# A change to a kernel

A Trainium2 kernel in raw Bass. Each change is traced through the code before it is run; then its result is given, and at the end why.

## The inputs

From the reference program:

~~~python
D_MODEL = 1024
BATCH = 1
SEQ = 1024
DEPTH = 1
CHUNK = 64
N_MIXERS = 2
D_FF = 2816
N_Q_HEADS = 16
N_KV_HEADS = 4
HEAD_DIM = 64
GQA_GROUP = N_Q_HEADS // N_KV_HEADS
Q_DIM = N_Q_HEADS * HEAD_DIM
KV_DIM = N_KV_HEADS * HEAD_DIM
QKV_DIM = Q_DIM + 2 * KV_DIM
WINDOW = 128
WINDOW_CHUNKS = WINDOW // CHUNK
N_PREV_CHUNKS = WINDOW_CHUNKS - 1
KEY_SPAN = WINDOW_CHUNKS * CHUNK
EXPAND = 2
D_INNER = EXPAND * D_MODEL
SSM_HEAD_DIM = 64
SSM_HEADS = D_INNER // SSM_HEAD_DIM
SSM_GROUPS = 8
HEADS_PER_GROUP = SSM_HEADS // SSM_GROUPS
D_STATE = 128
CONV_WIDTH = 4
CONV_DIM = D_INNER + 2 * SSM_GROUPS * D_STATE
IN_PROJ_DIM = D_INNER + CONV_DIM + SSM_HEADS
DT_MIN = 0.001
DT_MAX = 0.1
NORM_EPS = 1e-6
kernel_name = "hybrid_swa_sink_mamba2_macaron"
_drawn_inputs = setup_inputs
def setup_inputs(seed: int = 0) -> dict:
    key = jax.random.key(seed)
    ks = iter(jax.random.split(key, 40))
    n_attn = (DEPTH + N_MIXERS - 1) // N_MIXERS
    n_ssm = (DEPTH + N_MIXERS - 2) // N_MIXERS
    f32 = jnp.float32
    def nrm(shape, fan_in):
        return jax.random.normal(next(ks), shape, f32) * fan_in ** -0.5
    def gain(shape):
        return 1.0 + 0.02 * jax.random.normal(next(ks), shape, f32)
    def small(shape, s=0.01):
        return s * jax.random.normal(next(ks), shape, f32)
    x = jax.random.normal(next(ks), (BATCH, SEQ, D_MODEL), f32)
    u = jax.random.uniform(next(ks), (n_ssm, SSM_HEADS), f32)
    dt0 = jnp.exp(u * (math.log(DT_MAX) - math.log(DT_MIN)) + math.log(DT_MIN))
    dt_bias = dt0 + jnp.log(-jnp.expm1(-dt0))
    a_log = jnp.log(jax.random.uniform(next(ks), (n_ssm, SSM_HEADS), f32, 1.0, 16.0))
    return {
        "x": x,
        "ffn1_norm": gain((DEPTH, D_MODEL)),
        "ffn1_w_gate": nrm((DEPTH, D_MODEL, D_FF), D_MODEL),
        "ffn1_w_up": nrm((DEPTH, D_MODEL, D_FF), D_MODEL),
        "ffn1_w_down": nrm((DEPTH, D_FF, D_MODEL), D_FF),
        "mix_norm": gain((DEPTH, D_MODEL)),
        "ffn2_norm": gain((DEPTH, D_MODEL)),
        "ffn2_w_gate": nrm((DEPTH, D_MODEL, D_FF), D_MODEL),
        "ffn2_w_up": nrm((DEPTH, D_MODEL, D_FF), D_MODEL),
        "ffn2_w_down": nrm((DEPTH, D_FF, D_MODEL), D_FF),
        "attn_w_qkv": nrm((n_attn, D_MODEL, QKV_DIM), D_MODEL),
        "attn_b_qkv": small((n_attn, QKV_DIM)),
        "attn_sinks": small((n_attn, N_Q_HEADS), 0.5),
        "attn_w_o": nrm((n_attn, Q_DIM, D_MODEL), Q_DIM),
        "attn_b_o": small((n_attn, D_MODEL)),
        "ssm_w_in": nrm((n_ssm, D_MODEL, IN_PROJ_DIM), D_MODEL),
        "ssm_conv_w": nrm((n_ssm, CONV_WIDTH, CONV_DIM), CONV_WIDTH),
        "ssm_conv_b": small((n_ssm, CONV_DIM)),
        "ssm_dt_bias": dt_bias,
        "ssm_a_log": a_log,
        "ssm_d": gain((n_ssm, SSM_HEADS)),
        "ssm_norm": gain((n_ssm, D_INNER)),
        "ssm_w_out": nrm((n_ssm, D_INNER, D_MODEL), D_INNER),
        "final_norm": gain((D_MODEL,)),
    }
def setup_inputs(seed=0):
    import zlib
    import numpy as np
    out = dict(_drawn_inputs(seed))
    spreads = {}
    factors = {'ffn1_norm': 6.908,
     'mix_norm': 8.0,
     'ffn2_norm': 21.663,
     'attn_b_qkv': 5.3,
     'attn_sinks': 8.0,
     'attn_b_o': 46.32,
     'final_norm': 8.441}
    for name, (base, spread) in spreads.items():
        noise = np.random.default_rng([zlib.crc32(name.encode()), seed]).standard_normal(out[name].shape)
        drawn = base * np.exp(spread * noise) if base else spread * noise
        out[name] = __import__('jax').numpy.asarray(drawn.astype(out[name].dtype))
    for name, factor in factors.items():
        out[name] = (out[name] * factor).astype(out[name].dtype)
    return out
~~~

## The kernel

This version passes the check below. Parts that the changes do not touch are left out, as marked.

~~~python
from contextlib import ExitStack
import concourse.bass as bass
from concourse import mybir
P = 128
T, D, F = 1024, 1024, 2816
TT, KD = T // P, D // P
HALF = 512
GROUP = 2 * P
GROUPS = F // GROUP
HEADS, KV_HEADS, DH, CHUNK = 16, 4, 64, 64
KV_DIM = KV_HEADS * DH
EPS = 1e-6
RING = 4
TURN_LAG = 3
F32, F32R = mybir.dt.float32, mybir.dt.float32r
ALU, ACT, AX = mybir.AluOpType, mybir.ActivationFunctionType, mybir.AxisListType
DOWN_UNITS = 2 * TT
QKV_UNITS = 4 + 10
O_UNITS = 32
R_FFN1 = 0
R_QKV = R_FFN1 + GROUPS * DOWN_UNITS
R_O = R_QKV + 2 * QKV_UNITS
R_FFN2 = R_O + 2 * O_UNITS
S_FFN1 = 0
S_QKV = S_FFN1 + 6 * GROUPS
S_O = S_QKV + 24
S_FFN2 = S_O + 16
U_FFN1, U_FFN2 = 0, 4 * GROUPS
N_FFN1, N_MIX, N_FFN2, N_FINAL = 0, TT, 2 * TT, 3 * TT
QKV_TILES = [("v", 0, 0), ("v", 1, 0)] + [t for i in range(2)
                                          for t in [("k", i, 0)] + [("q", i, e) for e in range(4)]]
QKV_SLOT = [1, 3, 5]
Q_SLOT = {(0, 0): 4, (0, 1): 0, (1, 0): 2, (1, 1): 4}
SPLIT_AHEAD = [[16], [17], [18], [19, 20], [21], [22], [23], []]
def o_slots(group):
    if group % 2 == 0:
        return 1, 3
    return (0, 5) if group < 4 else (4, 5)
def turn_bank(m):
    return 4 + 2 * (m % 2) if m < N_FFN1 + TT else 2
def qkv_done(n):
    half, j = divmod(n, 12)
    return R_QKV + half * QKV_UNITS + (4 if j < 2 else 4 + j - 1)
def trunk(nc, x, ffn1_norm, ffn1_w_gate, ffn1_w_up, ffn1_w_down, mix_norm, ffn2_norm,
# ... lines 45 to 53 left out
    def sb(name, region, shape, dt=F32, skip=0):
        return nc.alloc_sbuf_tensor_at(name, shape, dt, offset=place[region] + skip)
    x_res = sb("x_res", "x", [P, TT, D])
    hT = sb("hT", "hT", [P, 2, KD, T], F32R)
    w = sb("w", "w", [P, 6, 2, KD * P], F32R)
    w_k = w[:, :, :, :].rearrange("p s v (k c) -> p s v k c", k=KD)
    stage_g = sb("stage_g", "stage_g", [P, KD, GROUP])
    stage_u = sb("stage_u", "stage_u", [P, KD, GROUP])
# ... lines 62 to 68 left out
    norm_w = sb("norm_w", "norm_w", [P, D])
# ... lines 70 to 83 left out
    TOP, NEG_MAX, SINK_ARG, SINK_EXP, SUM = range(5)
# ... lines 85 to 92 left out
    with ctx:
        def sem(name):
            return ctx.enter_context(nc.semaphore(name))
        def bank(name):
            return ctx.enter_context(nc.psum_tensor(name, [P, HALF], F32))
        banks = [bank(f"bank{n}") for n in range(8)]
        x_loaded = [sem(f"x_loaded{t}") for t in range(TT)]
        norm_w_loaded = sem("norm_w_loaded")
        bias_loaded = sem("bias_loaded")
        first_loaded = sem("first_loaded")
# ... lines 103 to 110 left out
        hi_done = sem("hi_done")
        split_done = sem("split_done")
        gate_up_done = sem("gate_up_done")
        gate_up_free = sem("gate_up_free")
        silu_done = sem("silu_done")
        a_hi_done = sem("a_hi_done")
        a_ready = sem("a_ready")
        ring_full = sem("ring_full")
        ring_free = sem("ring_free")
        square_done = sem("square_done")
        var_done = sem("var_done")
        root_done = sem("root_done")
        rstd_done = sem("rstd_done")
        weighted = sem("weighted")
        hn_done = sem("hn_done")
        turned = sem("turned")
        hT_hi_done = sem("hT_hi_done")
        hT_ready = sem("hT_ready")
        dve_step = sem("dve_step")
        b_o_added = sem("b_o_added")
        v_shifted = sem("v_shifted")
        v_zeroed = sem("v_zeroed")
        scores_done = sem("scores_done")
        max_done = sem("max_done")
        exp_done = sem("exp_done")
        probs_zeroed = sem("probs_zeroed")
        inv_done = sem("inv_done")
        probs_ready = sem("probs_ready")
        probs_turned = sem("probs_turned")
        probs_T_hi_done = sem("probs_T_hi_done")
        probs_T_ready = sem("probs_T_ready")
# ... lines 142 to 152 left out
        def _(sp):
            def row_of(vector):
                return vector.rearrange("(o n) -> o n", o=1).broadcast_to([P, D])
            def load_norm(vector, norms_before):
                if norms_before:
                    sp.wait_ge(weighted, norms_before)
                sp.dma_start(norm_w[:, :], row_of(vector)).then_inc(norm_w_loaded, 16)
            def load_gate_up(gate, up, column):
                sp.dma_start(stage_g[:, :, :], gate[:, bass.ds(column, GROUP)].rearrange("(k p) c -> p k c", p=P)
                             ).then_inc(gate_up_loaded, 16)
                sp.dma_start(stage_u[:, :, :], up[:, bass.ds(column, GROUP)].rearrange("(k p) c -> p k c", p=P)
                             ).then_inc(gate_up_loaded, 16)
            def load_down(down, row):
                sp.dma_start(stage_d[:, :, :], down[bass.ds(row, GROUP), :].rearrange("(f p) n -> p f n", p=P)
                             ).then_inc(down_loaded, 16)
            def load_groups(gate, up, down, s0):
                with sp.Fori(0, GROUPS - 1) as i:
                    sp.wait_ge(split_done, i * 6 + (s0 + 4))
                    load_gate_up(gate, up, i * GROUP + GROUP)
                    sp.wait_ge(split_done, i * 6 + (s0 + 6))
                    load_down(down, i * GROUP + GROUP)
            def load_x(t):
                sp.dma_start(x_res[:, t, :], x[t * P:(t + 1) * P, :]).then_inc(x_loaded[t], 16)
            def load_first(f):
                for weights, stage in ((ffn1_w_gate, stage_g), (ffn1_w_up, stage_u)):
                    sp.dma_start(stage[:, :, f * P:(f + 1) * P],
                                 weights[:, f * P:(f + 1) * P].rearrange("(k p) c -> p k c", p=P)
                                 ).then_inc(first_loaded if f == 0 else gate_up_loaded, 16)
            load_x(0)
            load_norm(ffn1_norm, 0)
# ... lines 183 to 195 left out
            with nc.allow_non_contiguous_dma(reason="a few hundred words of biases and sinks"):
                for s in range(2):
                    for i in range(2):
                        sp.dma_start(q_bias[64 * s:64 * s + 64, i, :], bq[s][:, i, :]).then_inc(bias_loaded, 16)
                    sp.dma_start(sink_raw[64 * s:64 * s + 64, :, :, :],
                                 sk[:, s].broadcast_to([64, 2, 2, 2])).then_inc(bias_loaded, 16)
                sp.dma_start(k_bias[:, :], bk).then_inc(bias_loaded, 16)
            sp.dma_start(v_bias[:, :], bv.broadcast_to([P, KV_DIM])).then_inc(bias_loaded, 16)
            load_groups(ffn1_w_gate, ffn1_w_up, ffn1_w_down, S_FFN1)
            load_norm(mix_norm, N_MIX)
            def load_qkv(n):
                sp.wait_ge(split_done, S_QKV - 2 if n < 2 else S_QKV + n - 1)
                kind, i, e = QKV_TILES[n % 12]
                dst = stage_qkv[:, n % 2]
                if kind == "q":
                    for s in range(2):
                        sp.dma_start(dst[:, :, 64 * s:64 * s + 64], wq_view[i, s, e]).then_inc(qkv_loaded[n % 2], 16)
                else:
                    sp.dma_start(dst, (wk_view if kind == "k" else wv_view)[i]).then_inc(qkv_loaded[n % 2], 16)
            def load_wo(m):
                sp.wait_ge(split_done, S_QKV if m < 2 else S_O + m - 1)
                i, e = divmod(m % 8, 4)
                for s in range(2):
                    sp.dma_start(stage_d[64 * s:64 * s + 64, m % 2, :], wo_view[i, s, e]).then_inc(wo_loaded[m % 2], 16)
            for n in range(2):
                load_qkv(n)
            for m in range(2):
                load_wo(m)
            sp.wait_ge(a_ready, U_FFN2)
            sp.dma_start(b_o_row[:, :], row_of(b_o)).then_inc(b_o_loaded, 16)
            for n in range(2, 24):
                load_qkv(n)
            load_norm(ffn2_norm, N_FFN2)
            for m in range(2, 16):
                load_wo(m)
            sp.wait_ge(scores_done, 32)
            load_gate_up(ffn2_w_gate, ffn2_w_up, 0)
            sp.wait_ge(split_done, S_FFN2)
            load_down(ffn2_w_down, 0)
            load_groups(ffn2_w_gate, ffn2_w_up, ffn2_w_down, S_FFN2)
            load_norm(final_norm, N_FINAL)
            for t in range(TT):
                sp.wait_ge(hn_done, N_FINAL + t + 1)
                sp.dma_start(out[t * P:(t + 1) * P, :], hn[:, t % 4, :]).then_inc(stored[t % 4], 16)
            for s in range(4):
                sp.wait_ge(stored[s], 16 * TT // 4)
        @block.gpsimd
        def _(pool):
            pool.memset(ident[:, :], 0.0).then_inc(ident_ready, 1)
            pool.wait_ge(ident_ready, 1)
            pool.affine_select(out=ident[:, :], in_=ident[:, :], compare_op=ALU.not_equal, fill=1.0,
                               base=0, pattern=[[-1, P]], channel_multiplier=1).then_inc(ident_ready, 1)
            def weigh(m):
                t = m % TT
                pool.wait_ge(norm_w_loaded, 16 * (m // TT + 1))
                if 4 <= m < N_FINAL + 4:
                    pool.wait_ge(turned, m - 3)
                pool.tensor_tensor(hn[:, m % 4, :], x_res[:, t, :], norm_w[:, :], ALU.mult).then_inc(weighted, 1)
            for t in range(TT):
                pool.wait_ge(x_loaded[t], 16)
                weigh(N_FFN1 + t)
            for t in range(TT):
                pool.wait_ge(ring_free, RING + R_QKV - 2 * (TT - 1 - t))
                weigh(N_MIX + t)
            pool.wait_ge(b_o_loaded, 16)
            for t in range(TT):
                pool.wait_ge(square_done, N_MIX + t + 1)
                pool.tensor_tensor(x_res[:, t, :], x_res[:, t, :], b_o_row[:, :], ALU.add).then_inc(b_o_added, 1)
            pool.wait_ge(ring_full, R_QKV)
            pool.memset(v_at[0:64, 0, :], 0.0).then_inc(v_zeroed, 1)
            for b in range(32):
                pool.wait_ge(inv_done, b + 1)
                if b in (0, 1, 8, 9):
                    pool.memset(probs[:, b % 4, 0:2, 0:CHUNK], 0.0).then_inc(probs_zeroed, 1)
                    pool.wait_ge(probs_zeroed, b + 1 if b < 8 else b - 5)
                pool.tensor_tensor(probs[:, b % 4], probs[:, b % 4],
                                   soft_inv[:, b % 4, :].rearrange("p (j o) -> p j o", o=1).broadcast_to([P, 4, P]),
                                   ALU.mult).then_inc(probs_ready, 1)
            pool.wait_ge(probs_turned, 32)
            for t in range(4):
                pool.wait_ge(ring_free, RING + R_O + O_UNITS)
                if t == 2:
                    pool.wait_ge(pv_done, 32)
                weigh(N_FFN2 + t)
            for t in range(4, TT):
                pool.wait_ge(ring_free, RING + R_FFN2 - 2 * (TT - 1 - t))
                weigh(N_FFN2 + t)
            for t in range(TT - 2):
                pool.wait_ge(ring_free, RING + R_FFN2 + GROUPS * DOWN_UNITS - 2 * (TT - 1 - t))
                if t >= 4:
                    pool.wait_ge(stored[t % 4], 16)
                weigh(N_FINAL + t)
        @block.tensor
        def _(pe):
            def three_passes(psum, parts, first, last):
                mm = None
                for n, ((w_hi, w_lo), (m_hi, m_lo)) in enumerate(parts):
                    for v, (lhs, rhs) in enumerate(((w_hi, m_hi), (w_hi, m_lo), (w_lo, m_hi))):
                        mm = pe.matmul(psum, lhs, rhs, start=(first and n == 0 and v == 0),
                                       stop=(last and n == len(parts) - 1 and v == 2))
                return mm
            def columns(slot, half, ks):
                return [((w_k[:, slot, 0, k, :], w_k[:, slot, 1, k, :]),
                         (hT[:, 0, k, half * HALF:(half + 1) * HALF], hT[:, 1, k, half * HALF:(half + 1) * HALF]))
                        for k in ks]
            def gate_up(f, half):
                three_passes(banks[2 * half][:, :], columns(f, half, range(KD)), True, True)
                return three_passes(banks[2 * half + 1][:, :], columns(2 + f, half, range(KD)), True, True)
            def turn(m):
                if m in (N_FFN1, N_MIX):
                    pe.wait_ge(ident_ready, 2) if m == N_FFN1 else pe.wait_ge(gate_up_free, 2 + U_FFN2)
                if m == N_FFN2:
                    pe.wait_ge(o_ready, 32)
                if m > N_FFN1 + TT:
                    pe.wait_ge(hT_ready, m)
                elif m >= 2:
                    pe.wait_ge(hT_ready, m - 1)
                pe.wait_ge(hn_done, m + 1)
                for k in range(KD):
                    mm = pe.transpose(banks[turn_bank(m) + k // 4][:, (k % 4) * P:(k % 4 + 1) * P],
                                      hn[:, m % 4, k * P:(k + 1) * P], ident[:, :])
                mm.then_inc(turned, 1)
            def first_gate_up(u0, s0, m0, turns):
                pe.wait_ge(hT_ready, m0 + 4)
                pe.wait_ge(gate_up_free, u0 + 1)
                for n in range(KD):
                    side, k = divmod(2 * n, KD)
                    if n in turns:
                        turn(m0 + turns[n])
                    if k == 0:
                        pe.wait_ge(split_done, s0 + 1 + side)
                    mm = three_passes(banks[side][:, :], columns(2 * side, 0, (k, k + 1)), k == 0, k + 2 == KD)
                mm.then_inc(gate_up_done, 1)
            def gate_up_unit(u0, s0, i, f, half, next_group=0):
                n = i * 4 + (u0 + 4 * next_group + 2 * f + half)
                pe.wait_ge(split_done, i * 6 + (s0 + 6 * next_group + 2 * f + 2))
                pe.wait_ge(gate_up_free, n + 1)
                gate_up(f, half).then_inc(gate_up_done, 1)
            def down_unit(r0, u0, s0, i, t, dh):
                d = 2 * t + dh
                if d == 0:
                    pe.wait_ge(split_done, i * 6 + (s0 + 6))
                if dh == 0 and t % 4 == 0:
                    pe.wait_ge(a_ready, i * 4 + (u0 + 3 + t // 4))
                pe.wait_ge(ring_free, i * DOWN_UNITS + (r0 + d + 1))
                three_passes(banks[4 + (r0 + d) % RING][:, :],
                             [((a_T[:, 0, f, t * P:(t + 1) * P], a_T[:, 1, f, t * P:(t + 1) * P]),
                               (w[:, 4 + f, 0, dh * HALF:(dh + 1) * HALF], w[:, 4 + f, 1, dh * HALF:(dh + 1) * HALF]))
                              for f in range(2)], True, True).then_inc(ring_full, 1)
            def swiglu(r0, u0, s0, m_next):
                with pe.Fori(0, GROUPS - 1) as i:
                    gate_up_unit(u0, s0, i, 0, 1)
                    gate_up_unit(u0, s0, i, 1, 0)
                    gate_up_unit(u0, s0, i, 1, 1)
                    for t in range(TT):
                        for dh in range(2):
                            down_unit(r0, u0, s0, i, t, dh)
                    gate_up_unit(u0, s0, i, 0, 0, next_group=1)
                i = GROUPS - 1
                gate_up_unit(u0, s0, i, 0, 1)
                gate_up_unit(u0, s0, i, 1, 0)
                gate_up_unit(u0, s0, i, 1, 1)
                for t in range(TT):
                    for dh in range(2):
                        down_unit(r0, u0, s0, i, t, dh)
                    if m_next is not None and t >= TURN_LAG:
                        turn(m_next + t - TURN_LAG)
            for t in range(4):
                turn(N_FFN1 + t)
            first_gate_up(U_FFN1, S_FFN1, N_FFN1, {1: 4, 3: 5, 5: 6, 6: 7})
            pe.wait_ge(hT_ready, N_FFN1 + TT)
            swiglu(R_FFN1, U_FFN1, S_FFN1, N_MIX)
            def v_unit(half, j):
                r = R_QKV + half * QKV_UNITS + j
                if j == 0:
                    pe.wait_ge(hT_ready, N_MIX + 4 * half + 4)
                    pe.wait_ge(split_done, S_QKV + 12 * half + 2)
                pe.wait_ge(ring_free, r + 1)
                t = 4 * half + j
                slots = slice(QKV_SLOT[0], QKV_SLOT[1] + 1, QKV_SLOT[1] - QKV_SLOT[0])
                three_passes(banks[4 + r % RING][:, 0:KV_DIM],
                             [((hT[:, 0, k, t * P:(t + 1) * P], hT[:, 1, k, t * P:(t + 1) * P]),
                               (w_k[:, slots, 0, k, :], w_k[:, slots, 1, k, :]))
                              for k in range(KD)], True, True).then_inc(ring_full, 1)
            def qk_unit(half, j, part=None):
                r = R_QKV + half * QKV_UNITS + j + 2
                if part != 1:
                    pe.wait_ge(split_done, S_QKV + 12 * half + j + 1)
                    pe.wait_ge(ring_free, r + 1)
                ks = range(KD) if part is None else range(4 * part, 4 * part + 4)
                mm = three_passes(banks[4 + r % RING][:, :], columns(QKV_SLOT[j % 3], half, ks),
                                  part != 1, part != 0)
                if part != 0:
                    mm.then_inc(ring_full, 1)
            def o_unit(half, n):
                g, rest = divmod(n, 8)
# ... lines 392 to 394 left out
                if rest == 0:
                    pe.wait_ge(split_done, S_O + 2 * (4 * half + g) + 2)
                pe.wait_ge(o_ready, 16 * half + 8 * (g // 2) + 2 * j + 2)
                pe.wait_ge(ring_free, r + 1)
# ... lines 399 to 403 left out
            def scores(u):
                half, i, j = u // 8, u % 8 // 4, u % 4
                pe.wait_ge(ring_free, RING + R_QKV + half * QKV_UNITS + (9 if i == 0 else 14))
                if u >= 1:
                    pe.wait_ge(exp_done, 2 * u)
                for s in range(2):
                    rows = slice(64 * s, 64 * s + 64)
                    for cc in range(2):
                        c = 2 * (4 * half + j) + cc
                        for pair in range(2):
# ... lines 414 to 419 left out
                            else:
                                mm = pe.matmul(banks[s][:, col:col + P], lhs,
                                               k_T[rows, i, 64 * (c - 1):64 * (c + 1)], start=True, stop=True)
                    mm.then_inc(scores_done, 1)
            def turn_probs(u):
                for s in range(2):
                    b = 2 * u + s
                    pe.wait_ge(probs_ready, b + 1)
                    if b >= 2:
                        pe.wait_ge(o_ready, b - 1)
                    else:
                        pe.wait_ge(hT_ready, N_MIX + TT)
                    for block_ in range(4):
                        mm = pe.transpose(banks[2 + s][:, block_ * P:(block_ + 1) * P], probs[:, b % 4, block_, :], ident[:, :])
                    mm.then_inc(probs_turned, 1)
            def times_v(u):
                pe.wait_ge(v_split_done, u + 1)
                for s in range(2):
                    pe.wait_ge(probs_T_ready, 2 * u + s + 1)
                    for cc in range(2):
                        cols = slice(cc * 256, (cc + 1) * 256)
                        mm = three_passes(banks[2 + s][:, cols],
                                          [((v_split[:, 0, cc, :], v_split[:, 1, cc, :]),
                                            (probs_T_hi[:, s, cols], probs_T_lo[:, s, cols]))], True, True)
                    mm.then_inc(pv_done, 1)
            for j in range(4):
                v_unit(0, j)
                if j < TURN_LAG:
                    turn(N_MIX + TT - TURN_LAG + j)
            for j in range(2, 12):
                qk_unit(0, j)
            pe.wait_ge(hT_ready, N_MIX + TT)
            for j in range(4):
                v_unit(1, j)
# ... lines 454 to 486 left out
            first_gate_up(U_FFN2, S_FFN2, N_FFN2, {2: 5, 4: 6, 6: 7})
            pe.wait_ge(hT_ready, N_FFN2 + TT)
            swiglu(R_FFN2, U_FFN2, S_FFN2, None)
        @block.scalar
        def _(act):
            def hi_of(stage, slot_view):
                act.activation(slot_view, stage, ACT.Copy).then_inc(hi_done, 1)
            def hi_gate_up(f):
                hi_of(stage_g[:, :, f * P:(f + 1) * P], w_k[:, f, 0])
                hi_of(stage_u[:, :, f * P:(f + 1) * P], w_k[:, 2 + f, 0])
            def hi_down():
                for f in range(2):
                    hi_of(stage_d[:, f, :], w[:, 4 + f, 0, :])
            def square(m):
                if m >= 4:
                    act.wait_ge(rstd_done, m - 3)
                if m >= 1:
                    act.wait_ge(square_done, m)
                act.activation(junk[:, :], x_res[:, m % TT, :], ACT.Square,
                               accum_out=stat[:, SS, m % 4:m % 4 + 1]).then_inc(square_done, 1)
            def root(m, tiles=1):
                act.wait_ge(var_done, m + tiles)
                act.activation(stat[:, R0, m % 4:m % 4 + tiles], stat[:, RVAR, m % 4:m % 4 + tiles],
                               ACT.Sqrt).then_inc(root_done, tiles)
            def scale(m):
                act.wait_ge(rstd_done, m + 1)
                act.wait_ge(weighted, m + 1)
                act.activation(hn[:, m % 4, :], hn[:, m % 4, :], ACT.Copy,
                               scale=stat[:, RSTD, m % 4:m % 4 + 1]).then_inc(hn_done, 1)
            def norm_back(m):
                t = m % TT
                act.wait_ge(turned, m + 1)
                for q in range(2):
                    act.activation(hT[:, 0, 4 * q:4 * q + 4, t * P:(t + 1) * P],
                                   banks[turn_bank(m) + q][:, :].rearrange("p (k c) -> p k c", k=4), ACT.Copy
                                   ).then_inc(hT_hi_done, 1)
            def hidden(u0, i, f, half):
                n = i * 4 + (u0 + 2 * f + half)
                act.wait_ge(gate_up_done, n + 1)
                act.wait_ge(gate_up_free, n + 1)
                act.activation(silu_g[:, half, :], banks[2 * half][:, :], ACT.Silu).then_inc(silu_done, 1)
                act.wait_ge(gate_up_free, n + 3)
                act.activation(a_T[:, 0, f, half * HALF:(half + 1) * HALF], a_full[:, half, :], ACT.Copy
                               ).then_inc(a_hi_done, 1)
            def swiglu(r0, u0, l0):
                with act.Fori(0, GROUPS - 1) as i:
                    hidden(u0, i, 0, 0)
                    hidden(u0, i, 0, 1)
                    act.wait_ge(gate_up_loaded, i * 32 + 32 * (l0 + 2))
                    hi_gate_up(0)
                    hidden(u0, i, 1, 0)
                    hidden(u0, i, 1, 1)
                    hi_gate_up(1)
                    act.wait_ge(down_loaded, i * 16 + 16 * (l0 + 2))
                    act.wait_ge(ring_full, i * DOWN_UNITS + (r0 + DOWN_UNITS))
                    hi_down()
                for f in range(2):
                    for half in range(2):
                        hidden(u0, GROUPS - 1, f, half)
            act.wait_ge(ring_free, RING)
            act.activation(stat[:, R0, 0:1], stat[:, RSTD, 0:1], ACT.Sqrt)
            for t in range(TT):
                act.wait_ge(x_loaded[t], 16)
                square(N_FFN1 + t)
                if t in (2, 3, 6, 7):
                    norm_back(N_FFN1 + t - 2)
                root(N_FFN1 + t)
                if t == 3:
                    act.wait_ge(first_loaded, 32)
                    hi_of(stage_g[:, :, 0:P], w_k[:, 0, 0])
                    norm_back(N_FFN1 + 2)
                    norm_back(N_FFN1 + 3)
                    hi_of(stage_u[:, :, 0:P], w_k[:, 2, 0])
            norm_back(N_FFN1 + TT - 2)
            act.wait_ge(gate_up_loaded, 32)
            hi_of(stage_g[:, :, P:2 * P], w_k[:, 1, 0])
            norm_back(N_FFN1 + TT - 1)
            hi_of(stage_u[:, :, P:2 * P], w_k[:, 3, 0])
            act.wait_ge(down_loaded, 16)
            hi_down()
            swiglu(R_FFN1, U_FFN1, 0)
            loads = [0, 0]
            def hi_qkv(n):
                loads[n % 2] += 32 if QKV_TILES[n % 12][0] == "q" else 16
                act.wait_ge(qkv_loaded[n % 2], loads[n % 2])
                if n < 3:
                    act.wait_ge(ring_full, R_QKV) if n == 2 else act.wait_ge(gate_up_done, U_FFN2)
                else:
                    act.wait_ge(ring_full, qkv_done(n - 3))
                hi_of(stage_qkv[:, n % 2], w_k[:, QKV_SLOT[n % 3], 0])
            for n in range(2):
                hi_qkv(n)
            for t in range(TT):
                if t >= 1:
                    root(N_MIX + t - 1)
                if t >= TURN_LAG:
                    norm_back(N_MIX + t - TURN_LAG)
# ... lines 584 to 593 left out
            def shift_v(half):
                for t in range(4 * half, 4 * half + 4):
                    act.wait_ge(ring_free, RING + R_QKV + half * QKV_UNITS + t % 4 + 1)
                    act.activation(v_at[64:128, 2 * t, :], v_at[0:64, 2 * t + 1, :], ACT.Copy).then_inc(v_shifted, 1)
                    if t < TT - 1:
                        act.activation(v_at[0:64, 2 * t + 2, :], v_at[64:128, 2 * t + 1, :], ACT.Copy
                                       ).then_inc(v_shifted, 1)
# ... lines 601 to 621 left out
            def take_probs(u):
                for s in range(2):
                    b = 2 * u + s
                    act.wait_ge(probs_turned, b + 1)
                    if b >= 2:
                        act.wait_ge(pv_done, b - 1)
                    else:
                        act.wait_ge(b_o_added, TT)
                    act.activation(probs_T_hi[:, s, :], banks[2 + s][:, :], ACT.Copy).then_inc(probs_T_hi_done, 1)
            def v_hi(u):
                half, i, j = u // 8, u % 8 // 4, u % 4
                t = 4 * half + j
                act.wait_ge(v_shifted, 2 * t + 1)
                if u == 0:
                    act.wait_ge(v_zeroed, 1)
                    act.wait_ge(turned, N_MIX + TT)
                else:
                    act.wait_ge(pv_done, 2 * u)
                act.activation(v_split[:, 0, :, :], v_at[:, 2 * t:2 * t + 2, i * P:(i + 1) * P], ACT.Copy
                               ).then_inc(v_hi_done, 1)
            def take_outputs(u):
                half, i, j = u // 8, u % 8 // 4, u % 4
                t = 4 * half + j
                for s in range(2):
                    b = 2 * u + s
                    rows = slice(64 * s, 64 * s + 64)
                    act.wait_ge(pv_done, b + 1)
                    act.activation(
                        hT[rows, 0, 4 * i:4 * i + 4, t * P:(t + 1) * P].rearrange("p e (c q) -> p e c q", c=2),
                        banks[2 + s][rows, :].rearrange("p (c e q) -> p e c q", c=2, e=4), ACT.Copy
                    ).then_inc(o_hi_done, 1)
            def hi_wo(m):
# ... lines 654 to 658 left out
                elif g == 1:
                    act.wait_ge(scores_done, 16) if slot == 0 else act.wait_ge(ring_full, qkv_done(23))
                elif slot == 4 and g == 5:
                    act.wait_ge(scores_done, 32)
# ... lines 663 to 711 left out
            for t in range(4, TT):
# ... lines 713 to 718 left out
                if t > 4:
                    scale(N_FFN2 + t - 1)
            root(N_FFN2 + TT - 1)
            norm_back(N_FFN2 + 5)
            scale(N_FFN2 + TT - 1)
            norm_back(N_FFN2 + 6)
            norm_back(N_FFN2 + 7)
            act.wait_ge(ring_full, R_O + 8 * 7)
            hi_gate_up(1)
            act.wait_ge(down_loaded, 16 * (GROUPS + 1))
            act.wait_ge(ring_full, R_FFN2)
            hi_down()
            swiglu(R_FFN2, U_FFN2, GROUPS)
            for t in range(TT):
                if t >= 1:
                    root(N_FINAL + t - 1)
                act.wait_ge(ring_free, RING + R_FFN2 + GROUPS * DOWN_UNITS - 2 * (TT - 1 - t))
                square(N_FINAL + t)
                if 1 <= t < TT - 1:
                    scale(N_FINAL + t - 1)
            root(N_FINAL + TT - 1)
        @block.vector
        def _(dve):
            steps = [0]
            def step(ins):
                steps[0] += 1
                ins.then_inc(dve_step, 1)
                dve.wait_ge(dve_step, steps[0])
            def lo_of(n, stage, hi, lo):
                dve.wait_ge(hi_done, n + 1)
                dve.tensor_tensor(lo, stage, hi.bitcast(F32), ALU.subtract).then_inc(split_done, 1)
            def lo_gate_up(n, f):
                lo_of(n, stage_g[:, :, f * P:(f + 1) * P], w_k[:, f, 0], w_k[:, f, 1])
                lo_of(n + 1, stage_u[:, :, f * P:(f + 1) * P], w_k[:, 2 + f, 0], w_k[:, 2 + f, 1])
            def lo_down(n):
                for f in range(2):
                    lo_of(n + f, stage_d[:, f, :], w[:, 4 + f, 0, :], w[:, 4 + f, 1, :])
            def variance(m, tiles=1):
                c = slice(m % 4, m % 4 + tiles)
                dve.wait_ge(square_done, m + tiles)
                step(dve.tensor_scalar(stat[:, VAR, c], stat[:, SS, c], 1.0 / D, EPS, ALU.mult, ALU.add))
                dve.reciprocal(stat[:, RVAR, c], stat[:, VAR, c]).then_inc(var_done, tiles)
            def rstd(m, tiles=1):
                c = slice(m % 4, m % 4 + tiles)
                dve.wait_ge(root_done, m + tiles)
                if tiles == 1:
                    step(dve.scalar_tensor_tensor(out=stat[:, CORR, c], in0=stat[:, R0, c], scalar=stat[:, R0, c],
                                                  in1=stat[:, VAR, c], op0=ALU.mult, op1=ALU.mult))
                else:
                    step(dve.tensor_tensor(stat[:, CORR, c], stat[:, R0, c], stat[:, R0, c], ALU.mult))
                    step(dve.tensor_tensor(stat[:, CORR, c], stat[:, CORR, c], stat[:, VAR, c], ALU.mult))
                step(dve.tensor_scalar(stat[:, CORR, c], stat[:, CORR, c], -0.5, 1.5, ALU.mult, ALU.add))
                dve.tensor_tensor(stat[:, RSTD, c], stat[:, R0, c], stat[:, CORR, c], ALU.mult).then_inc(rstd_done, tiles)
            def scale(m):
                dve.wait_ge(rstd_done, m + 1)
                dve.wait_ge(weighted, m + 1)
                dve.tensor_scalar(hn[:, m % 4, :], hn[:, m % 4, :], stat[:, RSTD, m % 4:m % 4 + 1], None,
                                  ALU.mult).then_inc(hn_done, 1)
            def finish(m):
                t = m % TT
                dve.wait_ge(rstd_done, m + 1)
                dve.wait_ge(norm_w_loaded, 16 * (m // TT + 1))
                if t >= 4:
                    dve.wait_ge(stored[m % 4], 16 * (t // 4))
                dve.scalar_tensor_tensor(out=hn[:, m % 4, :], in0=x_res[:, t, :], scalar=stat[:, RSTD, m % 4:m % 4 + 1],
                                         in1=norm_w[:, :], op0=ALU.mult, op1=ALU.mult).then_inc(hn_done, 1)
            def norm_back(m):
                t = m % TT
                for q in range(2):
                    dve.wait_ge(hT_hi_done, 2 * m + q + 1)
                    ins = dve.tensor_tensor(hT[:, 1, 4 * q:4 * q + 4, t * P:(t + 1) * P],
                                            banks[turn_bank(m) + q][:, :].rearrange("p (k c) -> p k c", k=4),
                                            hT[:, 0, 4 * q:4 * q + 4, t * P:(t + 1) * P].bitcast(F32), ALU.subtract)
                ins.then_inc(hT_ready, 1)
            def hidden(u0, i, f, half):
                n = i * 4 + (u0 + 2 * f + half)
                dve.wait_ge(silu_done, n + 1)
                dve.tensor_tensor(a_full[:, half, :], silu_g[:, half, :], banks[2 * half + 1][:, :], ALU.mult
                                  ).then_inc(gate_up_free, 1)
                dve.wait_ge(a_hi_done, n + 1)
                cols = slice(half * HALF, (half + 1) * HALF)
                dve.tensor_tensor(a_T[:, 1, f, cols], a_full[:, half, :], a_T[:, 0, f, cols].bitcast(F32),
                                  ALU.subtract).then_inc(a_ready, 1)
            def add_to_x(r, bank_, t, dh, factor):
                dve.wait_ge(ring_full, r + 1)
                cols = x_res[:, t, dh * HALF:(dh + 1) * HALF]
                dve.scalar_tensor_tensor(out=cols, in0=banks[4 + bank_][:, :], scalar=factor, in1=cols,
                                         op0=ALU.mult, op1=ALU.add).then_inc(ring_free, 1)
            def add_down(r0, i, t):
                for dh in range(2):
                    add_to_x(i * DOWN_UNITS + (r0 + 2 * t + dh), (r0 + 2 * t + dh) % RING, t, dh, 0.5)
            def swiglu(r0, u0, s0):
                with dve.Fori(0, GROUPS - 1) as i:
                    hidden(u0, i, 0, 0)
                    hidden(u0, i, 0, 1)
                    lo_gate_up(i * 6 + (s0 + 6), 0)
                    hidden(u0, i, 1, 0)
                    hidden(u0, i, 1, 1)
                    add_down(r0, i, 0)
                    add_down(r0, i, 1)
                    lo_gate_up(i * 6 + (s0 + 8), 1)
                    for t in range(2, TT):
                        add_down(r0, i, t)
                    lo_down(i * 6 + (s0 + 10))
                for f in range(2):
                    for half in range(2):
                        hidden(u0, GROUPS - 1, f, half)
            dve.memset(stat[:, RSTD, 0:1], 1.0).then_inc(ring_free, RING)
            dve.memset(stat[:, RSTD, 1:2], 1.0).then_inc(gate_up_free, 2)
            for t in range(TT):
                variance(N_FFN1 + t)
                if t in (2, 3, 6, 7):
                    norm_back(N_FFN1 + t - 2)
                rstd(N_FFN1 + t)
                scale(N_FFN1 + t)
                if t == 3:
                    lo_of(S_FFN1, stage_g[:, :, 0:P], w_k[:, 0, 0], w_k[:, 0, 1])
                    norm_back(N_FFN1 + 2)
                    norm_back(N_FFN1 + 3)
                    lo_of(S_FFN1 + 1, stage_u[:, :, 0:P], w_k[:, 2, 0], w_k[:, 2, 1])
            norm_back(N_FFN1 + TT - 2)
            lo_of(S_FFN1 + 2, stage_g[:, :, P:2 * P], w_k[:, 1, 0], w_k[:, 1, 1])
            norm_back(N_FFN1 + TT - 1)
            lo_of(S_FFN1 + 3, stage_u[:, :, P:2 * P], w_k[:, 3, 0], w_k[:, 3, 1])
            lo_down(S_FFN1 + 4)
            dve.wait_ge(bias_loaded, 8 * 16)
            for cc in range(2):
                dve.tensor_scalar(neg_sink[:, :, :, 2 * cc:2 * cc + 2], sink_raw[:, :, :, :], -1.0, None, ALU.mult
                                  ).then_inc(sink_ready, 1)
            swiglu(R_FFN1, U_FFN1, S_FFN1)
            def lo_qkv(n):
                lo_of(S_QKV + n, stage_qkv[:, n % 2], w_k[:, QKV_SLOT[n % 3], 0], w_k[:, QKV_SLOT[n % 3], 1])
            def take_v(half, j):
                r = R_QKV + half * QKV_UNITS + j
                dve.wait_ge(ring_full, r + 1)
                dve.tensor_tensor(v_at[:, 2 * (4 * half + j) + 1, :], banks[4 + r % RING][:, 0:KV_DIM],
                                  v_bias[:, :], ALU.add).then_inc(ring_free, 1)
            def take_qk(half, j):
                r = R_QKV + half * QKV_UNITS + j + 2
                kind, i, e = QKV_TILES[j]
                dve.wait_ge(ring_full, r + 1)
                src = banks[4 + r % RING][:, :]
                if kind == "k":
                    ins = dve.tensor_scalar(k_T[:, i, half * HALF:(half + 1) * HALF], src, k_bias[:, i:i + 1], None,
                                            ALU.add)
                else:
                    ins = dve.tensor_scalar(q_T[half, i][:, :, e, :], src.rearrange("p (c q) -> p c q", q=CHUNK), q_bias[:, i, e:e + 1], DH ** -0.5,
                                            ALU.add, ALU.mult)
                ins.then_inc(ring_free, 1)
# ... lines 868 to 891 left out
            def maxima(u):
                half, i, j = u // 8, u % 8 // 4, u % 4
                for s in range(2):
                    b = 2 * u + s
                    dve.wait_ge(scores_done, b + 1)
                    step(dve.tensor_reduce(soft[:, TOP, b % 4, :], banks[s][:, :].rearrange("p (j k) -> p j k", j=4),
                                           AX.X, ALU.max, negate=True))
                    step(dve.tensor_tensor(soft[:, NEG_MAX, b % 4, :], soft[:, TOP, b % 4, :], neg_sink[:, i, s, :],
                                           ALU.min))
                    dve.tensor_tensor(soft[:, SINK_ARG, b % 4, :], soft[:, NEG_MAX, b % 4, :], neg_sink[:, i, s, :],
                                      ALU.subtract).then_inc(max_done, 1)
            def inverses(u):
                for s in range(2):
                    b = 2 * u + s
                    dve.wait_ge(exp_done, b + 1)
                    step(dve.tensor_tensor(soft[:, SUM, b % 4, :], soft[:, SUM, b % 4, :], soft[:, SINK_EXP, b % 4, :],
                                           ALU.add))
                    dve.reciprocal(soft_inv[:, b % 4, :], soft[:, SUM, b % 4, :]).then_inc(inv_done, 1)
            def v_lo(u):
                half, i, j = u // 8, u % 8 // 4, u % 4
                t = 4 * half + j
                dve.wait_ge(v_hi_done, u + 1)
                dve.tensor_tensor(v_split[:, 1, :, :], v_at[:, 2 * t:2 * t + 2, i * P:(i + 1) * P],
                                  v_split[:, 0, :, :].bitcast(F32), ALU.subtract).then_inc(v_split_done, 1)
            def take_probs(u):
                for s in range(2):
                    dve.wait_ge(probs_T_hi_done, 2 * u + s + 1)
                    dve.tensor_tensor(probs_T_lo[:, s, :], banks[2 + s][:, :], probs_T_hi[:, s, :].bitcast(F32),
                                      ALU.subtract).then_inc(probs_T_ready, 1)
            def take_outputs(u):
                half, i, j = u // 8, u % 8 // 4, u % 4
                t = 4 * half + j
                for s in range(2):
                    b = 2 * u + s
                    rows = slice(64 * s, 64 * s + 64)
                    dve.wait_ge(o_hi_done, b + 1)
                    def heads(v):
                        return hT[rows, v, 4 * i:4 * i + 4, t * P:(t + 1) * P].rearrange("p e (c q) -> p e c q", c=2)
                    dve.tensor_tensor(heads(1), banks[2 + s][rows, :].rearrange("p (c e q) -> p e c q", c=2, e=4),
                                      heads(0).bitcast(F32), ALU.subtract).then_inc(o_ready, 1)
            def lo_wo(m):
                slot = o_slots(m // 2)[m % 2]
                lo_of(S_O + m, stage_d[:, m % 2, :], w[:, slot, 0, :], w[:, slot, 1, :])
            def add_o(half, n):
                r = R_O + half * O_UNITS + n
                add_to_x(r, r % RING, 4 * half + n % 8 // 2, n % 2, 1.0)
# ... lines 938 to 998 left out
            for t in range(4, TT):
                if t > 4:
                    variance(N_FFN2 + t - 1)
                add_o(1, 16 + 2 * t)
                add_o(1, 17 + 2 * t)
                if t in (4, 7):
                    norm_back(N_FFN2 + (3 if t == 4 else 4))
                if t > 4:
                    rstd(N_FFN2 + t - 1)
            variance(N_FFN2 + TT - 1)
            rstd(N_FFN2 + TT - 1)
            for t in range(5, TT):
                norm_back(N_FFN2 + t)
            lo_gate_up(S_FFN2 + 2, 1)
            lo_down(S_FFN2 + 4)
            swiglu(R_FFN2, U_FFN2, S_FFN2)
            for t in range(TT):
                if t >= 1:
                    variance(N_FINAL + t - 1)
                add_down(R_FFN2, GROUPS - 1, t)
                if t >= 1:
                    rstd(N_FINAL + t - 1)
                if t == TT - 1:
                    finish(N_FINAL + t - 1)
            variance(N_FINAL + TT - 1)
            rstd(N_FINAL + TT - 1)
            finish(N_FINAL + TT - 1)
_SHAPES = {
    "x": [T, D], "ffn1_norm": [D], "ffn1_w_gate": [D, F], "ffn1_w_up": [D, F], "ffn1_w_down": [F, D],
    "mix_norm": [D], "ffn2_norm": [D], "ffn2_w_gate": [D, F], "ffn2_w_up": [D, F], "ffn2_w_down": [F, D],
    "attn_w_qkv": [D, HEADS * DH + 2 * KV_DIM], "attn_b_qkv": [HEADS * DH + 2 * KV_DIM], "attn_sinks": [HEADS],
    "attn_w_o": [HEADS * DH, D], "attn_b_o": [D], "final_norm": [D],
}
def kernel(**inputs):
    import numpy as np
    import concourse.bacc as bacc
    from concourse.bass_utils import run_bass_kernel_spmd
    nc = bacc.Bacc("TRN2", target_bir_lowering=False, num_devices=1,
                   dynamic_dma_scratch_size=8192)
    arrays, args = {}, []
    for name, shape in _SHAPES.items():
        arrays[f"in_{name}"] = np.ascontiguousarray(inputs[name]).reshape(shape)
        args.append(nc.dram_tensor(f"in_{name}", shape, F32, kind="ExternalInput").ap())
    args.append(nc.dram_tensor("out_dram", [T, D], F32, kind="ExternalOutput").ap())
# ... lines 1043 to 1046 left out
~~~

## The check

Each version is built for the chip and then run in the instruction-level simulator with its race detector on. The run must end, and the outputs must be finite and agree with the reference within bounds. A version can fail by a data race, a semaphore race, a deadlock, NaN or inf, wrong values, a read of memory that it has not written, or a refusal by the build. The simulator fills memory that was never written with NaN and refuses most reads of bytes that still belong to an earlier tile.

## Change 1, to the kernel above

~~~diff
--- before.py
+++ after.py
@@ -123,6 +123,7 @@
         rstd_done = sem("rstd_done")
         weighted = sem("weighted")
         hn_done = sem("hn_done")
+        last_finished = sem("last_finished")
         turned = sem("turned")
         hT_hi_done = sem("hT_hi_done")
         hT_ready = sem("hT_ready")
@@ -235,7 +236,7 @@
             load_groups(ffn2_w_gate, ffn2_w_up, ffn2_w_down, S_FFN2)
             load_norm(final_norm, N_FINAL)
             for t in range(TT):
-                sp.wait_ge(hn_done, N_FINAL + t + 1)
+                sp.wait_ge(hn_done, N_FINAL + t + 1) if t < TT - 1 else sp.wait_ge(last_finished, 1)
                 sp.dma_start(out[t * P:(t + 1) * P, :], hn[:, t % 4, :]).then_inc(stored[t % 4], 16)
             for s in range(4):
                 sp.wait_ge(stored[s], 16 * TT // 4)
@@ -280,7 +281,7 @@
             for t in range(4, TT):
                 pool.wait_ge(ring_free, RING + R_FFN2 - 2 * (TT - 1 - t))
                 weigh(N_FFN2 + t)
-            for t in range(TT - 2):
+            for t in range(TT - 1):
                 pool.wait_ge(ring_free, RING + R_FFN2 + GROUPS * DOWN_UNITS - 2 * (TT - 1 - t))
                 if t >= 4:
                     pool.wait_ge(stored[t % 4], 16)
@@ -360,9 +361,26 @@
                         down_unit(r0, u0, s0, i, t, dh)
                     if m_next is not None and t >= TURN_LAG:
                         turn(m_next + t - TURN_LAG)
-            for t in range(4):
+            for t in range(3):
                 turn(N_FFN1 + t)
-            first_gate_up(U_FFN1, S_FFN1, N_FFN1, {1: 4, 3: 5, 5: 6, 6: 7})
+            pe.wait_ge(gate_up_free, U_FFN1 + 1)
+            for part in range(2):
+                cols = slice(256 * part, 256 * part + 256)
+                pe.wait_ge(hT_ready, N_FFN1 + 2 * part + 2)
+                pe.wait_ge(split_done, S_FFN1 + 1)
+                for k0 in (0, 4):
+                    if part == 0 and k0 == 4:
+                        turn(N_FFN1 + 3)
+                    three_passes(banks[0][:, cols],
+                                 [((w_k[:, 0, 0, k, :], w_k[:, 0, 1, k, :]), (hT[:, 0, k, cols], hT[:, 1, k, cols]))
+                                  for k in range(k0, k0 + 4)], k0 == 0, k0 == 4)
+            pe.wait_ge(split_done, S_FFN1 + 2)
+            for k in range(0, KD, 2):
+                if k:
+                    turn(N_FFN1 + 3 + k // 2)
+                mm = three_passes(banks[1][:, :], columns(2, 0, (k, k + 1)), k == 0, k + 2 == KD)
+            mm.then_inc(gate_up_done, 1)
+            turn(N_FFN1 + 7)
             pe.wait_ge(hT_ready, N_FFN1 + TT)
             swiglu(R_FFN1, U_FFN1, S_FFN1, N_MIX)
             def v_unit(half, j):
@@ -545,19 +563,25 @@
                         hidden(u0, GROUPS - 1, f, half)
             act.wait_ge(ring_free, RING)
             act.activation(stat[:, R0, 0:1], stat[:, RSTD, 0:1], ACT.Sqrt)
-            for t in range(TT):
+            for t in range(4):
                 act.wait_ge(x_loaded[t], 16)
                 square(N_FFN1 + t)
-                if t in (2, 3, 6, 7):
+                if t >= 2:
                     norm_back(N_FFN1 + t - 2)
                 root(N_FFN1 + t)
-                if t == 3:
-                    act.wait_ge(first_loaded, 32)
-                    hi_of(stage_g[:, :, 0:P], w_k[:, 0, 0])
-                    norm_back(N_FFN1 + 2)
+            act.wait_ge(first_loaded, 32)
+            hi_of(stage_g[:, :, 0:P], w_k[:, 0, 0])
+            norm_back(N_FFN1 + 2)
+            for t in range(4, TT):
+                act.wait_ge(x_loaded[t], 16)
+                square(N_FFN1 + t)
+                if t == 5:
+                    hi_of(stage_u[:, :, 0:P], w_k[:, 2, 0])
+                if t == 6:
                     norm_back(N_FFN1 + 3)
-                    hi_of(stage_u[:, :, 0:P], w_k[:, 2, 0])
-            norm_back(N_FFN1 + TT - 2)
+            root(N_FFN1 + 4, 4)
+            for t in range(4, TT - 1):
+                norm_back(N_FFN1 + t)
             act.wait_ge(gate_up_loaded, 32)
             hi_of(stage_g[:, :, P:2 * P], w_k[:, 1, 0])
             norm_back(N_FFN1 + TT - 1)
@@ -737,6 +761,7 @@
                 if 1 <= t < TT - 1:
                     scale(N_FINAL + t - 1)
             root(N_FINAL + TT - 1)
+            scale(N_FINAL + TT - 2)
         @block.vector
         def _(dve):
             steps = [0]
@@ -781,7 +806,7 @@
                 if t >= 4:
                     dve.wait_ge(stored[m % 4], 16 * (t // 4))
                 dve.scalar_tensor_tensor(out=hn[:, m % 4, :], in0=x_res[:, t, :], scalar=stat[:, RSTD, m % 4:m % 4 + 1],
-                                         in1=norm_w[:, :], op0=ALU.mult, op1=ALU.mult).then_inc(hn_done, 1)
+                                         in1=norm_w[:, :], op0=ALU.mult, op1=ALU.mult).then_inc(last_finished, 1)
             def norm_back(m):
                 t = m % TT
                 for q in range(2):
@@ -825,18 +850,23 @@
                         hidden(u0, GROUPS - 1, f, half)
             dve.memset(stat[:, RSTD, 0:1], 1.0).then_inc(ring_free, RING)
             dve.memset(stat[:, RSTD, 1:2], 1.0).then_inc(gate_up_free, 2)
-            for t in range(TT):
+            for t in range(4):
                 variance(N_FFN1 + t)
-                if t in (2, 3, 6, 7):
+                if t >= 2:
                     norm_back(N_FFN1 + t - 2)
+                if t == 3:
+                    lo_of(S_FFN1, stage_g[:, :, 0:P], w_k[:, 0, 0], w_k[:, 0, 1])
                 rstd(N_FFN1 + t)
                 scale(N_FFN1 + t)
-                if t == 3:
-                    lo_of(S_FFN1, stage_g[:, :, 0:P], w_k[:, 0, 0], w_k[:, 0, 1])
-                    norm_back(N_FFN1 + 2)
-                    norm_back(N_FFN1 + 3)
-                    lo_of(S_FFN1 + 1, stage_u[:, :, 0:P], w_k[:, 2, 0], w_k[:, 2, 1])
-            norm_back(N_FFN1 + TT - 2)
+            norm_back(N_FFN1 + 2)
+            lo_of(S_FFN1 + 1, stage_u[:, :, 0:P], w_k[:, 2, 0], w_k[:, 2, 1])
+            norm_back(N_FFN1 + 3)
+            variance(N_FFN1 + 4, 4)
+            rstd(N_FFN1 + 4, 4)
+            scale(N_FFN1 + 4)
+            for t in range(5, TT):
+                scale(N_FFN1 + t)
+                norm_back(N_FFN1 + t - 1)
             lo_of(S_FFN1 + 2, stage_g[:, :, P:2 * P], w_k[:, 1, 0], w_k[:, 1, 1])
             norm_back(N_FFN1 + TT - 1)
             lo_of(S_FFN1 + 3, stage_u[:, :, P:2 * P], w_k[:, 3, 0], w_k[:, 3, 1])
@@ -1018,8 +1048,6 @@
                 add_down(R_FFN2, GROUPS - 1, t)
                 if t >= 1:
                     rstd(N_FINAL + t - 1)
-                if t == TT - 1:
-                    finish(N_FINAL + t - 1)
             variance(N_FINAL + TT - 1)
             rstd(N_FINAL + TT - 1)
             finish(N_FINAL + TT - 1)
~~~

### Trace

1. The diff, hunk by hunk.
 - New semaphore `last_finished`.
 - SP's last store (t=7) waits on `last_finished` instead of `hn_done`.
 - Pool's final `weigh` loop also covers t=6 (hn slot 2).
 - PE start: three turns first, then bank 0 filled in two 256-column halves, bank 1 with `turn(4..6)` interleaved, and `turn(7)` last.
 - ACT start: tiles 0-3 singly, tiles 4-7 squared and then rooted together; `hi_of` and `norm_back` move.
 - ACT end: `scale(N_FINAL+6)` added.
 - `finish` increments `last_finished`.
 - DVE start: reordered, with `variance(4,4)` and `rstd(4,4)`.
 - DVE end: `finish(N_FINAL+6)` removed.

2. Final stores. Who now raises `hn_done` to 31? ACT scales `N_FINAL+0..5` in the loop (t=1..6), then `scale(N_FINAL + TT - 2)` is m=30, so the count goes 25..31. SP waits for 25..31 at t=0..6, then `last_finished >= 1`. The only printed call of `finish` left is m=31, so exactly one increment meets that wait. The tail of `hn_done` now comes from a single engine in order, where before both ACT and DVE raised it.

3. hn slots at the end. `weigh(30)` writes slot 30%4=2 after `stored[2] >= 16`, which is the whole store of t=2. Its x_res tile is guarded by `ring_free` less 2*(7-6)=2, so both halves of tile 6 have been added. `finish(31)` writes slot 3 after `stored[3] >= 16*(7//4)` = 16. The norm row is covered by `norm_w_loaded >= 64` in both.

4. Could the added `scale(30)` block? It waits for `rstd_done >= 31` and `weighted >= 31`. DVE at t=7 runs `variance(30)`, the adds and `rstd(30)`, then `variance(31)`. ACT supplies `root(30)`, `square(31)` and `root(31)` before `scale(30)`. DVE needs nothing from `scale(30)`, and the store of t=7 comes later on SP only. RSTD column 2 is not rewritten after m=30. No cycle forms.

5. PE start, turns. `turn(0)` and `turn(1)` need `hn_done` 1 and 2; `turn(2)` needs `hT_ready >= 1` and `hn_done >= 3`. Banks are 4,5 for even m and 6,7 for odd. DVE reaches `norm_back(0)` at t=2 after `variance(2)`; ACT's `norm_back(0)` needs `turned >= 1`. Both can proceed, and `scale(2)` follows.

6. The DVE placement of `lo_of(S_FFN1,...)` before `rstd(3)` is suspicious: does ACT's `hi_of` need `rstd(3)`? ACT at t=3 does `square(3)`, `norm_back(1)` (turned 2) and `root(3)` (var_done 4, given by `variance(3)` earlier in the same trip), then `first_loaded >= 32` and `hi_of`. Nothing there depends on `rstd(3)`. So `hi_done` reaches 1, `split_done` 1, then `rstd(3)` and `scale(3)` run, giving hn_done 4.

7. PE part 0 waits for `hT_ready >= 2` (tiles 0,1, exactly columns 0:256) and `split_done >= 1`, both available by step 6. After four k, `turn(3)` waits for `hT_ready >= 2` and `hn_done >= 4`; the former frees banks 6,7. Part 1 waits for `hT_ready >= 4`, covering columns 256:512.

8. Written bits in bank 0. Part 0 starts at k=0 and the calls for k=4..7 have no start, so they add. `turn(3)` between them touches only banks 6,7. Part 1's start clears the bits of all of bank 0, including columns 0:256. The Trainium skill's PSUM page says that a first matmul clears bits and not data, over the whole bank. Part 0 has received its last pass by then, so its data stays and nothing more is added there. The operands are [128,128] against [128,256], within one bank.

9. ACT then runs `norm_back(2)` (turned 3, step 5), `square(4)` (rstd_done 1), `square(5)` (2) and `hi_of(stage_u)`, giving hi_done 2. Next come `square(6)` (3), `norm_back(3)` (turned 4) and `square(7)` (4). `turned = 4` needs only `scale(3)` and part 0. DVE meanwhile does `norm_back(2)`, `lo_of(1)` on hi_done 2, and `norm_back(3)` on hT_hi_done 8. `stage_u` is loaded, since the same `first_loaded >= 32` covers both transfers.

10. The group of four. `variance(4,4)` waits for `square_done >= 8` and writes VAR and RVAR columns 0:4; `var_done` rises by 4 to 8. ACT's `root(4,4)` waits for 8 and writes R0 0:4. Old readers: RVAR was read by `root(0..3)`, closed by `rstd(3)`'s root_done 4; R0 was read by `rstd(3)`, closed by `square(7)`'s rstd_done 4; SS by `square`'s own rstd waits. `rstd(4,4)` takes the two-instruction form with every intermediate stepped, and `rstd_done` becomes 8. `step` counts in Python, so the extra step moves later waits with it. RSTD 0:4 is overwritten after DVE's own `scale(0..3)`, with stepped waits between.

11. Turns 4 to 7 against DVE. `scale(4)` needs weighted 5, and `weigh(4)` needs turned 1. PE after part 1 waits for split_done 2, does k=0,1 in bank 1, then:
 - k=2: `turn(4)`: hT_ready 3, hn_done 5.
 - k=4: `turn(5)`: hT_ready 4, hn_done 6.
 - k=6: `turn(6)`: hT_ready 5, hn_done 7.
 - after the increment: `turn(7)`: hT_ready 6, hn_done 8.
 DVE does scale 5, back 4, scale 6, back 5, scale 7, back 6. `norm_back(4)` needs turned 5, available after `scale(4)`; `turn(6)` needs back 4 and scale 6; `turn(7)` needs back 5 and scale 7. Each precedes its consumer.

12. ACT does `norm_back(4..6)`, then `hi_of` for g1 (hi_done 3), `norm_back(7)` and u1 (4). DVE takes `lo_of(2)`, `norm_back(7)`, `lo_of(3)` in matching order. Every tile 0..7 is turned and taken back once, so the later `turned` and `hT_ready` values of 8 hold.

13. Is `gate_up_done` enough for bank 0? It sits on bank 1's last matmul, and the tensor engine page states that matmuls complete in program order, so bank 0 is finished too. `gate_up_free >= 1` comes from the DVE memset's 2. DVE and ACT touch neither bank before `hidden`. While bank 1 accumulates, norm readers use banks 4-7 only.

14. Lines 183-195, with SP's early load order, are unseen; the printed waits need only that those loads arrive. Other left-out parts are untouched by the diff. The riskiest new access is part 1's start in bank 0 beside finished columns, closed by the PSUM rule that bits and not data are cleared. The next is the grouped overwrite of `stat` columns 0:4, closed by `square(7)`'s wait and `rstd(3)`'s root_done wait. No fault was found, so the forecast is a pass.

Verdict before the run: it passes the check (chance of passing: 91 in 100).

### Result

The version passed the check.

## Why change 1 passed

A near version failed with a semaphore race:

~~~text
SemaphoreRace: SP (I-301) waits for semaphore $138 hn_done >= 31, which can be met by Activation (I-5100) (incremented it to 31) and also by DVE (I-6610) (incremented it to 32): on hardware the wait may pass after either.
~~~

From that version to this one:

~~~diff
--- before.py
+++ after.py
@@ -124,4 +124,5 @@
         weighted = sem("weighted")
         hn_done = sem("hn_done")
+        last_finished = sem("last_finished")
         turned = sem("turned")
         hT_hi_done = sem("hT_hi_done")
@@ -236,5 +237,5 @@
             load_norm(final_norm, N_FINAL)
             for t in range(TT):
-                sp.wait_ge(hn_done, N_FINAL + t + 1)
+                sp.wait_ge(hn_done, N_FINAL + t + 1) if t < TT - 1 else sp.wait_ge(last_finished, 1)
                 sp.dma_start(out[t * P:(t + 1) * P, :], hn[:, t % 4, :]).then_inc(stored[t % 4], 16)
             for s in range(4):
@@ -376,11 +377,8 @@
             pe.wait_ge(split_done, S_FFN1 + 2)
             for k in range(0, KD, 2):
-                if k == 4:
-                    turn(N_FFN1 + 4)
-                if k == 6:
-                    turn(N_FFN1 + 5)
+                if k:
+                    turn(N_FFN1 + 3 + k // 2)
                 mm = three_passes(banks[1][:, :], columns(2, 0, (k, k + 1)), k == 0, k + 2 == KD)
             mm.then_inc(gate_up_done, 1)
-            turn(N_FFN1 + 6)
             turn(N_FFN1 + 7)
             pe.wait_ge(hT_ready, N_FFN1 + TT)
@@ -575,9 +573,11 @@
             hi_of(stage_g[:, :, 0:P], w_k[:, 0, 0])
             norm_back(N_FFN1 + 2)
-            norm_back(N_FFN1 + 3)
-            hi_of(stage_u[:, :, 0:P], w_k[:, 2, 0])
             for t in range(4, TT):
                 act.wait_ge(x_loaded[t], 16)
                 square(N_FFN1 + t)
+                if t == 5:
+                    hi_of(stage_u[:, :, 0:P], w_k[:, 2, 0])
+                if t == 6:
+                    norm_back(N_FFN1 + 3)
             root(N_FFN1 + 4, 4)
             for t in range(4, TT - 1):
@@ -807,5 +807,5 @@
                     dve.wait_ge(stored[m % 4], 16 * (t // 4))
                 dve.scalar_tensor_tensor(out=hn[:, m % 4, :], in0=x_res[:, t, :], scalar=stat[:, RSTD, m % 4:m % 4 + 1],
-                                         in1=norm_w[:, :], op0=ALU.mult, op1=ALU.mult).then_inc(hn_done, 1)
+                                         in1=norm_w[:, :], op0=ALU.mult, op1=ALU.mult).then_inc(last_finished, 1)
             def norm_back(m):
                 t = m % TT
@@ -860,6 +860,6 @@
                 scale(N_FFN1 + t)
             norm_back(N_FFN1 + 2)
+            lo_of(S_FFN1 + 1, stage_u[:, :, 0:P], w_k[:, 2, 0], w_k[:, 2, 1])
             norm_back(N_FFN1 + 3)
-            lo_of(S_FFN1 + 1, stage_u[:, :, 0:P], w_k[:, 2, 0], w_k[:, 2, 1])
             variance(N_FFN1 + 4, 4)
             rstd(N_FFN1 + 4, 4)
~~~

The place most likely to break was the end of the output, where a wait on one semaphore could be met by two engines. In the near version `finish` still raised `hn_done`, so ACT's `scale(N_FINAL + TT - 2)` and DVE's `finish(N_FINAL + TT - 1)` both incremented it with nothing ordering them: `finish` waits for `rstd_done`, `norm_w_loaded` and `stored[3]`, never for ACT's last scale. The message shows this: SP's wait for `hn_done >= 31` can be met by Activation (to 31) or by DVE (to 32 in that run's order). If DVE came first, SP could store hn slot 2 before tile 6 was scaled.

Here `finish` ends in `.then_inc(last_finished, 1)`, and SP's last store uses `sp.wait_ge(last_finished, 1)`. `hn_done` then runs 25 to 31 from ACT alone for the final norm, and `last_finished` has one incrementer. The deciding rule is that an increment which a wait does not count, but which could meet it in place of one it counted, must be ordered after that wait or after the increments it counted; the message reports one ordered after neither.

The start also holds. Part 1's start in bank 0 clears written bits of the whole bank, but part 0's columns receive nothing more, and the PSUM page says that bits and not data are cleared.

On a chip. No chip run of this version is shown, and a pass in the simulator leaves that open.

The trace in hindsight. The forecast was right. Step 2 decided it: one engine raises the tail of `hn_done`, and `last_finished` has a single increment. Step 8 closes the bank 0 risk and step 10 the grouped statistics; step 11's counts (hT_ready 3 to 6, hn_done 5 to 8) agree with `turn`.

Step 2's remark that before "both ACT and DVE raised it" is about the tail of `hn_done` and is true there: ACT's scales raised it to 30 and DVE's two `finish` calls to 31 and 32. Over the whole kernel both engines still raise `hn_done`: DVE for the first norm, ACT for the second feed-forward norm. The pass settles in the simulator the doubts about the start order. Step 14 rested on unseen SP lines for load order.

To carry over. When the last producer of a sequence moves to another engine, check whether one engine's increment, not counted by a wait, is ordered after neither that wait nor the other engine's increments that it counted; a separate semaphore for the odd producer closes it.
